# A change to a kernel

A Trainium2 kernel in Tile. Each change is traced through the code before it is run; then its result is given, and at the end why.

## The inputs

From the reference program:

~~~python
D_MODEL = 1024
BATCH = 1
SEQ = 1024
DEPTH = 1
DEC_BATCH = 1
DEC_SEQ = 32
PAST_LEN = 512
CHUNK = 64
CONV_W = 4
D_LRU = D_MODEL
LRU_HEADS = 8
LRU_BLOCK = D_LRU // LRU_HEADS
LRU_C = 8.0
D_SSD = D_MODEL
SSD_HEADS = 16
SSD_HEAD_DIM = D_SSD // SSD_HEADS
SSD_GROUPS = 2
SSD_HPG = SSD_HEADS // SSD_GROUPS
SSD_STATE = 128
D_XBC = D_SSD + 2 * SSD_GROUPS * SSD_STATE
D_MIX = D_LRU + D_SSD
IN_COLS = 2 * D_LRU + D_XBC + D_SSD + SSD_HEADS
EPS = 1e-6
kernel_name = "hawk_ssd_parallel_streaming_encoder_step"
_drawn_inputs = setup_inputs
def setup_inputs(seed: int = 0) -> dict:
    key = jax.random.key(seed)
    ks = jax.random.split(key, 32)
    nrm = lambda k, s, sc: jax.random.normal(k, s, jnp.float32) * sc
    a0 = jax.random.uniform(ks[20], (DEPTH, D_LRU), jnp.float32, 0.9, 0.999)
    dt0 = jnp.exp(jax.random.uniform(ks[21], (DEPTH, SSD_HEADS), jnp.float32,
                                     np.log(1e-3), np.log(1e-1)))
    return {
        'x_prompt': nrm(ks[0], (BATCH, SEQ, D_MODEL), 1.0),
        'x_sample': nrm(ks[1], (DEC_BATCH, DEC_SEQ, D_MODEL), 1.0),
        'c_prompt': nrm(ks[2], (BATCH, D_MODEL), 1.0),
        'c_sample': nrm(ks[3], (DEC_BATCH, D_MODEL), 1.0),
        'state_lru_conv': nrm(ks[4], (DEPTH, DEC_BATCH, CONV_W - 1, D_LRU), 1.0),
        'state_lru_h': nrm(ks[5], (DEPTH, DEC_BATCH, D_LRU), 1.0),
        'state_ssd_conv': nrm(ks[6], (DEPTH, DEC_BATCH, CONV_W - 1, D_XBC), 1.0),
        'state_ssd': nrm(ks[7], (DEPTH, DEC_BATCH, SSD_GROUPS, SSD_HPG, SSD_HEAD_DIM, SSD_STATE), 0.1),
        'norm_g': 1.0 + nrm(ks[8], (DEPTH, D_MODEL), 0.02),
        'w_ada': nrm(ks[9], (DEPTH, D_MODEL, 3 * D_MODEL), 0.5 * D_MODEL ** -0.5),
        'b_ada': nrm(ks[10], (DEPTH, 3 * D_MODEL), 0.01),
        'w_in': nrm(ks[11], (DEPTH, D_MODEL, IN_COLS), D_MODEL ** -0.5),
        'lru_conv_w': nrm(ks[12], (DEPTH, CONV_W, D_LRU), CONV_W ** -0.5),
        'lru_conv_b': nrm(ks[13], (DEPTH, D_LRU), 0.01),
        'lru_w_a': nrm(ks[14], (DEPTH, LRU_HEADS, LRU_BLOCK, LRU_BLOCK), LRU_BLOCK ** -0.5),
        'lru_b_a': nrm(ks[15], (DEPTH, D_LRU), 0.01),
        'lru_w_x': nrm(ks[16], (DEPTH, LRU_HEADS, LRU_BLOCK, LRU_BLOCK), LRU_BLOCK ** -0.5),
        'lru_b_x': nrm(ks[17], (DEPTH, D_LRU), 0.01),
        'lru_lambda': jnp.log(a0) - jnp.log1p(-a0),
        'ssd_conv_w': nrm(ks[18], (DEPTH, CONV_W, D_XBC), CONV_W ** -0.5),
        'ssd_conv_b': nrm(ks[19], (DEPTH, D_XBC), 0.01),
        'ssd_dt_bias': dt0 + jnp.log(-jnp.expm1(-dt0)),
        'ssd_a_log': jnp.log(jax.random.uniform(ks[22], (DEPTH, SSD_HEADS), jnp.float32, 1.0, 16.0)),
        'ssd_d': 1.0 + nrm(ks[23], (DEPTH, SSD_HEADS), 0.1),
        'ssd_norm_g': 1.0 + nrm(ks[24], (DEPTH, D_SSD), 0.02),
        'w_out': nrm(ks[25], (DEPTH, D_MIX, D_MODEL), D_MIX ** -0.5),
        'final_norm_g': 1.0 + nrm(ks[26], (D_MODEL,), 0.02),
    }
def setup_inputs(seed=0):
    import zlib
    import numpy as np
    out = dict(_drawn_inputs(seed))
    spreads = {}
    factors = {'lru_b_a': 26.518,
     'lru_b_x': 8.0,
     'ssd_conv_b': 3.297,
     'ssd_d': 8.0,
     'ssd_norm_g': 27.243,
     'final_norm_g': 7.664}
    for name, (base, spread) in spreads.items():
        noise = np.random.default_rng([zlib.crc32(name.encode()), seed]).standard_normal(out[name].shape)
        drawn = base * np.exp(spread * noise) if base else spread * noise
        out[name] = __import__('jax').numpy.asarray(drawn.astype(out[name].dtype))
    for name, factor in factors.items():
        out[name] = (out[name] * factor).astype(out[name].dtype)
    return out
~~~

## The kernel

This version passes the check below. Parts that the changes do not touch are left out, as marked.

~~~python
from contextlib import ExitStack
import concourse.bass as bass
import concourse.tile as tile
from concourse import mybir
from concourse._compat import with_exitstack
from concourse.masks import make_identity
F32 = mybir.dt.float32
F32R = mybir.dt.float32r
AF = mybir.ActivationFunctionType
OP = mybir.AluOpType
D = 1024
T = 1024
TS = 32
KT = 8
Q = 128
NCH = 8
TW = 1060
S0 = 1028
HW = 1058
RAW = TW + 3
EPS = 1e-6
BLK = ((0, 384), (384, 384), (768, 290))
OBLK = ((0, 384), (384, 384), (768, 292))
OW = 384
P_NG, P_BADA, P_LCW, P_LCB = 0, 8, 32, 64
P_BA, P_BX, P_LAM = 72, 80, 88
P_SCW, P_SCB, P_SD, P_SNG, P_FG = 96, 144, 156, 164, 172
P_LH, P_LCS, P_SCS = 180, 188, 212
P_DTB, P_ALOG = 248, 264
NPAR = 280
WARM = 8
@with_exitstack
def encoder_step(ctx: ExitStack, tc: tile.TileContext, a, o):
    nc = tc.nc
    PS = bass.MemoryType.PSUM
    left = tc.using_default_side("left")
    ctx.enter_context(left)
    const = ctx.enter_context(tc.tile_pool(name="const", bufs=1))
    wpool = ctx.enter_context(tc.tile_pool(name="wpool", bufs=2))
    psum = ctx.enter_context(tc.tile_pool(name="psum", bufs=4, space=PS))
    dram = ctx.enter_context(tc.tile_pool(name="dram", bufs=1, space=bass.MemoryType.DRAM))
    dma = nc.sync.dma_start
    def pbank(shape, name, tag="g"):
        return psum.tile(shape, F32, name=name, tag=tag)
    cT = const.tile([128, KT, 2], F32, name="cT")
    par = const.tile([128, NPAR], F32, name="par")
    def pc(base, i=0, n=1):
        return par[:, base + i:base + i + n]
    ident = const.tile([128, 128], F32, name="ident")
    ones = const.tile([128, 160], F32, name="ones")
    eps = const.tile([128, 1], F32, name="eps")
    ge = const.tile([128, 128], F32, name="ge")
    sel = const.tile([4, 2], F32, name="sel")
    def fetch_unit(src):
        raw = wpool.tile([128, KT, 128], F32, name="wraw", tag="wraw", bufs=3)
        dma(raw, src)
        return raw
    def split_unit(raw, pool=None, tag="", eng=nc.vector):
        hi = (pool or wpool).tile([128, KT, 128], F32R, name="whi", tag="whi" + tag, bufs=1 if pool else 3)
        nc.scalar.copy(hi, raw)
        lo = (pool or wpool).tile([128, KT, 128], F32R, name="wlo", tag="wlo" + tag, bufs=1 if pool else 3)
        eng.tensor_sub(lo, raw, hi.bitcast(F32))
        return hi, lo
    def load_unit(src):
        return split_unit(fetch_unit(src))
    sc = const.tile([128, KT, 2], F32, name="sc")
    cst = const.tile([128, KT, 4], F32R, name="cst")
    Acol = const.tile([128, KT, 2], F32, name="Acol")
    gate = const.tile([128, KT, 2], F32, name="gate")
    b1 = const.tile([128, KT], F32, name="b1")
    def ada_split(ps, w):
        for kk in range(KT):
            nc.tensor.matmul(ps, lhsT=cst[:, kk, :], rhs=w[0][:, kk, :], start=(kk == 0), stop=False)
            nc.tensor.matmul(ps, lhsT=cst[:, kk, :], rhs=w[1][:, kk, :], start=False, stop=(kk == KT - 1))
    def ada_columns(row, r, k0, n):
        pcol = pbank([128, n, 2], "ada_c")
        for i in range(n):
            nc.tensor.matmul(pcol[:, i, :], lhsT=row[0:r, (k0 + i) * 128:(k0 + i + 1) * 128], rhs=sel[0:r],
                             start=True, stop=True)
        return pcol
    with tc.using_default_side("right"):
        rpool = ctx.enter_context(tc.tile_pool(name="rpool", bufs=1))
    hpool_cm = tc.tile_pool(name="hpool", bufs=1)
    hpool = hpool_cm.__enter__()
    hhi = hpool.tile([128, KT, HW], F32R, name="hhi")
    hlo = hpool.tile([128, KT, HW], F32R, name="hlo")
    cpool_cm = tc.tile_pool(name="cpool", bufs=1)
    cpool = cpool_cm.__enter__()
    st_cm = tc.tile_pool(name="startup", bufs=1)
# ... lines 90 to 92 left out
    xrs = st.tile([128, 9], F32, name="xrs")
    def load_x(i):
        if i < 7:
            xtok[i] = st.tile([128, D], F32, name=f"xtok{i}")
        else:
            xtok[i] = cpool.tile([128, D], F32, name=f"xtok{i}", tag="u", bufs=2)
        dma(xtok[i][0:xtiles[i][1]], xtiles[i][0])
    def stat_x(i):
        r = xtiles[i][1]
        rs = xrs[0:r, i:i + 1]
        junk = cpool.tile([128, D], F32, name="junk", tag="zs", bufs=1)
        nc.scalar.activation(junk[0:r], xtok[i][0:r], AF.Square, accum_out=rs)
        nc.scalar.activation(rs, rs, AF.Sqrt, scale=1.0 / D, bias=eps[0:r])
    def norm_x(i):
        r = xtiles[i][1]
        rs = xrs[0:r, i:i + 1]
        nc.vector.reciprocal(rs, rs)
        nc.vector.tensor_scalar(xtok[i][0:r], xtok[i][0:r], rs, None, op0=OP.mult)
    def h_tile(g, k):
        c0 = BLK[g][0]
# ... lines 113 to 118 left out
        parts = [(0, off, 0)] if g < 2 else [(0, 256, 0), (256, 288, 1)]
        for (s, e, w) in parts:
            sl = slice(c0 + s, c0 + e)
            nc.scalar.activation(hhi[:, k, sl], ps[:, s:e], AF.Copy, scale=Acol[:, k, w:w + 1])
            nc.vector.scalar_tensor_tensor(hlo[:, k, sl], ps[:, s:e], Acol[:, k, w:w + 1],
                                           hhi[:, k, sl].bitcast(F32), op0=OP.mult, op1=OP.subtract)
    def mm_part(out, w, b, kk):
        hi, lo = w
        c0, n = BLK[b]
        hh = hhi[:, kk, c0:c0 + n]
        hl = hlo[:, kk, c0:c0 + n]
        nc.tensor.matmul(out, lhsT=hi[:, kk, :], rhs=hh, start=(kk == 0), stop=False)
        nc.tensor.matmul(out, lhsT=hi[:, kk, :], rhs=hl, start=False, stop=False)
        nc.tensor.matmul(out, lhsT=lo[:, kk, :], rhs=hh, start=False, stop=(kk == KT - 1))
    def mm_block(out, w, b):
        for kk in range(KT):
            mm_part(out, w, b, kk)
    EV = {0: ((0, 384, 0, 0),), 1: ((0, 384, 384, 0),), 2: ((0, 256, 768, 0), (256, 288, S0, 1))}
    def evacuate(dst, off, func, banks, P, order):
        sb = wpool.tile([128, 2], F32, name="sb", tag="sb", bufs=3)
        nc.vector.tensor_copy(sb[0:P], banks[2][0:P, 288:290])
        for b in order:
            for (s, e, d, w) in EV[b]:
                nc.scalar.activation(dst[0:P, off + d:off + d + e - s], banks[b][0:P, s:e], func,
                                     bias=sb[0:P, w:w + 1])
    def project(w, order=(2, 0, 1), banks=None):
        banks = dict(banks or {})
        for b in order:
            if b not in banks:
                banks[b] = pbank([128, BLK[b][1]], f"pj{b}", tag="main")
                mm_block(banks[b], w, b)
        return banks
    wdt = st.tile([128, KT, 16], F32, name="wdt")
    wd = st.tile([128, KT, 48], F32R, name="wd")
    dtp = st.tile([48, TW], F32, name="dtp")
    dsb = st.tile([48, 2], F32, name="dsb")
    srow = st.tile([4, D], F32, name="srow", tag="srow", bufs=1)
    shift = st.tile([128, KT, 2], F32, name="shift")
    bk_b0, bk_b1 = {}, {}
    def dt_part(pd, b, kk):
        c0, n = BLK[b]
        nc.tensor.matmul(pd, lhsT=wd[:, kk, :], rhs=hhi[:, kk, c0:c0 + n], start=(kk == 0), stop=False)
        nc.tensor.matmul(pd, lhsT=wd[:, kk, :], rhs=hlo[:, kk, c0:c0 + n], start=False, stop=(kk == KT - 1))
    def dt_out(pd, b):
        for (s, e, d, w) in EV[b]:
            nc.scalar.copy(dtp[:, d:d + e - s], pd[:, s:e])
    with tc.manual_schedule():
# ... lines 166 to 179 left out
        nc.vector.tensor_scalar(b1, pc(P_BADA, 8, 8), 1.0, None, op0=OP.add)
        def scale_columns(k):
            pcol = ada_columns(srow, 2, k, 4)
            ac = Acol[:, k:k + 4, :]
            nc.vector.tensor_add(ac, pcol, b1[:, k:k + 4, None].to_broadcast([128, 4, 2]))
            nc.vector.tensor_mul(ac, ac, pc(P_NG, k, 4)[:, :, None].to_broadcast([128, 4, 2]))
        for u in range(KT):
            raw = st.tile([128, KT, 128], F32, name="sraw", tag="sraw", bufs=4)
# ... lines 188 to 209 left out
        def sh_fetch():
            if len(shr) < len(seq):
                shr.append(fetch_unit(seq[len(shr)]))
        def sh_split(u):
            q = u if u < 5 else u + 1
            shw[u] = split_unit(shr[q], eng=nc.gpsimd if u % 3 == 0 else nc.vector)
            sh_fetch()
        def sh_mm(u):
            shp[u] = pbank([4, 128], "ada_s")
            ada_split(shp[u], shw.pop(u))
        def sh_row(u):
            nc.vector.tensor_copy(hrow[:, u * 128:(u + 1) * 128], shp.pop(u))
# ... lines 222 to 242 left out
        hrow = st.tile([4, D], F32, name="hrow", tag="srow", bufs=1)
# ... lines 244 to 296 left out
        for kk in range(KT):
# ... lines 298 to 304 left out
    dtv = const.tile([128, 9, 16], F32, name="dtv")
    nc.gpsimd.memset(dtv, -1.0e4)
    pt = pbank([128, 9, 48], "dtT")
    for c in range(9):
        t0, L = (c * 128, 128) if c < 8 else (S0, TS)
        nc.tensor.transpose(pt[0:L, c, :], dtp[:, t0:t0 + L], ident[0:48, 0:48])
    for (L, c0, n) in ((128, 0, 8), (32, 8, 1)):
# ... lines 312 to 314 left out
    dt_tm = const.tile([128, 9, 16], F32, name="dt_tm")
    w_tm = const.tile([128, 9, 16], F32, name="w_tm")
    dec_bc = const.tile([128, 10, 16], F32, name="dec_bc")
    sp8 = const.tile([128, 8], F32, name="sp8")
    sp8n = const.tile([128, 8], F32, name="sp8n")
    sp16n = const.tile([128, 8], F32, name="sp16n")
    dA_d = dram.tile([16, TW], F32, name="dA_d")
    E_d = dram.tile([16, TW], F32, name="E_d")
    cso = const.tile([128, 20, 2, 3], F32, name="cso")
    def to_raw(banks, unit, state, order=(2, 0, 1)):
        raw = cpool.tile([128, RAW], F32, name="raw", tag="raw", bufs=2)
        nc.gpsimd.memset(raw[:, 0:3], 0.0)
        nc.gpsimd.memset(raw[:, 1027:1028], 0.0)
        nc.gpsimd.tensor_copy(raw[:, 1028:1031], state)
        evacuate(raw, 3, AF.Identity, banks, 128, order)
        nc.gpsimd.tensor_copy(cso[:, unit, 0, :], raw[:, 1024:1027])
        nc.gpsimd.tensor_copy(cso[:, unit, 1, :], raw[:, 1060:1063])
        return raw
    def ssd_raw(banks, t, order=(2, 0, 1)):
        return to_raw(banks, 8 + t, par[:, P_SCS + 3 * t:P_SCS + 3 * t + 3], order)
    def lru_raw(banks, t):
        return to_raw(banks, t, par[:, P_LCS + 3 * t:P_LCS + 3 * t + 3])
    def conv(raw, wcol, bcol):
        u = cpool.tile([128, TW], F32, name="u", tag="u", bufs=2)
        nc.scalar.activation(u, raw[:, 3:3 + TW], AF.Identity, scale=wcol(3), bias=bcol)
        for k in range(3):
            nc.vector.scalar_tensor_tensor(u, raw[:, k:k + TW], wcol(k), u, op0=OP.mult, op1=OP.add)
        return u
    def ssd_conv(raw, t):
        return conv(raw, lambda k: pc(P_SCW, 12 * k + t), pc(P_SCB, t))
    ss_cm = tc.tile_pool(name="ssdc", bufs=1)
    st_cm.__exit__(None, None, None)
    scn = ss_cm.__enter__()
    CT = scn.tile([128, 2, TW], F32, name="CT")
    CBm = scn.tile([128, 2, TW], F32, name="CBm")
    B_tm = scn.tile([128, 2, 9, 128], F32, name="B_tm")
    mask = scn.tile([128, TW], F32, name="mask")
    nc.gpsimd.memset(mask, 1.0)
    nc.gpsimd.affine_select(out=mask[:, 0:T], in_=mask[:, 0:T], pattern=[[0, 8], [1, 128]],
                            compare_op=OP.is_gt, fill=0.0, base=0, channel_multiplier=-1)
    nc.gpsimd.affine_select(out=mask[:, S0:TW], in_=mask[:, S0:TW], pattern=[[1, 32]],
                            compare_op=OP.is_gt, fill=0.0, base=0, channel_multiplier=-1)
    nc.gpsimd.memset(CBm[:, :, T:TW], 0.0)
    yz_d = dram.tile([8, 128, TW], F32, name="yz_d")
    tw_cm = tc.tile_pool(name="ssdw", bufs=1)
    tw = tw_cm.__enter__()
    def softplus(buf, out, v, w):
        t1, t2, t3 = (buf[:, i * w:(i + 1) * w] for i in range(3))
        nc.scalar.activation(t1, v, AF.Abs)
        nc.scalar.activation(t1, t1, AF.Exp, scale=-1.0)
        nc.vector.tensor_scalar(t2, t1, 2.0, None, op0=OP.add)
        nc.vector.reciprocal(t2, t2)
        nc.vector.tensor_mul(t1, t1, t2)
        nc.vector.tensor_mul(t2, t1, t1)
        nc.vector.tensor_scalar(t3, t2, 1.0 / 17, 1.0 / 15, op0=OP.mult, op1=OP.add)
        for d in (13, 11, 9, 7, 5, 3, 1):
            nc.vector.tensor_mul(t3, t3, t2)
            nc.vector.tensor_scalar(t3, t3, 1.0 / d, None, op0=OP.add)
        nc.vector.scalar_tensor_tensor(t3, t1, 2.0, t3, op0=OP.mult, op1=OP.mult)
        nc.vector.scalar_tensor_tensor(out, v, 0.0, t3, op0=OP.max, op1=OP.add)
    def dt_chain():
        buf = tw.tile([128, TW], F32, name="dtbuf", tag="y", bufs=1)
        flat = [t.rearrange("p c h -> p (c h)") for t in (dt_tm, w_tm, dtv)]
        softplus(buf, flat[0], flat[2], 144)
        nega = buf[:, 0:16]
        nc.scalar.activation(nega, pc(P_ALOG, 0, 16), AF.Exp)
        nc.vector.tensor_scalar(nega, nega, -1.0, None, op0=OP.mult)
        dA = buf[:, 144:288]
        nc.vector.tensor_mul(dA.rearrange("p (c h) -> p c h", h=16), dt_tm, nega[:, None, :].to_broadcast([128, 9, 16]))
        ps = pbank([128, 2, 144], "cs")
        nc.tensor.matmul(ps[:, 0, :], lhsT=ge, rhs=dA, start=True, stop=True)
        nc.tensor.matmul(ps[:, 1, :], lhsT=ones[:, 0:128], rhs=dA, start=True, stop=True)
        Ee = buf[:, 288:432]
        cs = buf[:, 432:576]
# ... lines 389 to 392 left out
        nc.vector.tensor_mul(flat[1], cs, flat[0])
        nc.gpsimd.memset(dec_bc, 0.0)
        nc.scalar.activation(dec_bc[:, 1:8, :].rearrange("p c h -> p (c h)"), ps[:, 1, 16:128], AF.Exp)
        nc.scalar.activation(dec_bc[:, 9, :], ps[:, 1, 128:144], AF.Exp)
        rows = tw.tile([128, TW], F32, name="dtrows", tag="E", bufs=1)
        nc.gpsimd.memset(rows[:, 0:328], 0.0)
        for i, (t, dst) in enumerate(((dA, dA_d), (Ee, E_d))):
            o0 = 164 * i
            pt = pbank([128, 160], "dtT2")
            nc.tensor.transpose(pt[:, 0:128], t[:, 0:128], ident)
            nc.tensor.transpose(pt[0:16, 128:160], t[0:32, 128:144], ident[0:32, 0:32])
            nc.vector.tensor_copy(rows[:, o0:o0 + 128], pt[:, 0:128])
            nc.vector.tensor_copy(rows[0:16, o0 + 132:o0 + 164], pt[0:16, 128:160])
            for c in range(NCH):
                dma(dst[:, c * 128:(c + 1) * 128], rows[c * 16:(c + 1) * 16, o0:o0 + 128])
            dma(dst[:, T:TW], rows[0:16, o0 + 128:o0 + 164])
        lamn = tw.tile([128, 32], F32, name="lamn", tag="lamn", bufs=1)
        nc.vector.tensor_scalar(lamn[:, 0:8], pc(P_LAM, 0, 8), -1.0, None, op0=OP.mult)
        softplus(lamn[:, 8:32], sp8, lamn[:, 0:8], 8)
        nc.vector.tensor_scalar(sp8, sp8, 8.0, None, op0=OP.mult)
        nc.vector.tensor_scalar(sp8n, sp8, -1.0, None, op0=OP.mult)
        nc.vector.tensor_scalar(sp16n, sp8, -2.0, None, op0=OP.mult)
    def chunk_cols(c):
        return (c * Q, Q) if c < NCH else (S0, TS)
    BT = {}
    def b_post(g, banks, order):
        u = ssd_conv(ssd_raw(banks, 8 + g, order), 8 + g)
        bt = tw.tile([128, TW], F32, name="bt", tag="M", bufs=2)
        nc.scalar.activation(bt, u, AF.Silu)
        BT[g] = bt
        for cs_ in (range(0, 4), range(4, 8), range(8, 9)):
            n = len(cs_)
            pt = pbank([128, n, 128], "bT")
            for i, c in enumerate(cs_):
                c0, L = chunk_cols(c)
                nc.tensor.transpose(pt[0:L, i, :], bt[:, c0:c0 + L], ident)
            nc.scalar.copy(B_tm[0:L, g, cs_[0]:cs_[0] + n, :], pt[0:L])
    def c_post(g, banks):
        u = ssd_conv(ssd_raw(banks, 10 + g), 10 + g)
        nc.scalar.activation(CT[:, g, :], u, AF.Silu)
        for cs_ in (range(0, 4), range(4, 8), range(8, 9)):
            n = len(cs_)
            L = chunk_cols(cs_[0])[1]
            pt = pbank([128, n, L], "cb")
            for i, c in enumerate(cs_):
                c0, L = chunk_cols(c)
                nc.tensor.matmul(pt[0:L, i, :], lhsT=BT[g][:, c0:c0 + L], rhs=CT[:, g, c0:c0 + L],
                                 start=True, stop=True)
            c0 = chunk_cols(cs_[0])[0]
            dst = CBm[0:L, g, c0:c0 + n * L].rearrange("p (c l) -> p c l", l=L)
            nc.vector.tensor_mul(dst, pt[0:L], ge[0:L, None, 0:L].to_broadcast([L, n, L]))
    b_post(0, bk_b0, (0, 1, 2))
    b_post(1, project(wB1, (2, 0, 1), bk_b1), (0, 2, 1))
    dt_chain()
    for g in range(2):
        w = load_unit(a["w_in"][26 + g])
        c_post(g, project(w))
    ssqs = {}
    batches = (range(0, 4), range(4, 8), range(8, 9))
    def ssd_chain(j, bx):
        g = j // 4
        E = tw.tile([128, TW], F32, name="E", tag="E", bufs=1)
        for h in range(2):
            dma(E[64 * h:64 * h + 64, :], E_d[2 * j + h:2 * j + h + 1, :].to_broadcast([64, TW]))
        st0 = tw.tile([128, 128], F32, name="st0", tag="st0", bufs=2)
        dma(st0, a["s_ssd"][j])
        Ms = []
        for h in range(2):
            M = tw.tile([128, TW], F32, name="M", tag="M", bufs=2)
            dma(M, dA_d[2 * j + h:2 * j + h + 1, :].to_broadcast([128, TW]))
            nc.vector.tensor_tensor_scan(M, M, mask, 0.0, op0=OP.add, op1=OP.mult)
            nc.scalar.activation(M, M, AF.Exp)
            nc.vector.tensor_mul(M, M, CBm[:, g, :])
            Ms.append(M)
        xs = ssd_conv(bx, j)
        nc.scalar.activation(xs, xs, AF.Silu)
        xdt = tw.tile([128, 9, 2, 64], F32, name="xdt", tag="xdt", bufs=1)
        xw = tw.tile([128, 9, 2, 64], F32, name="xw", tag="xw", bufs=1)
        dS = tw.tile([128, 128, 10], F32, name="dS", tag="dS", bufs=1)
        dk = tw.tile([128, 128, 10], F32, name="dk", tag="dk", bufs=1)
        nc.gpsimd.tensor_copy(dS[:, :, 8], st0)
        nc.scalar.copy(dk.rearrange("p (h q) c -> p h q c", h=2),
                       dec_bc[:, :, 2 * j:2 * j + 2].rearrange("p c h -> p h c")[:, :, None, :]
                       .to_broadcast([128, 2, 64, 10]))
        for cs_ in batches:
            n = len(cs_)
            c0 = cs_[0]
            pt = pbank([128, n, 2, 64], "xsT")
            for i, c in enumerate(cs_):
                t0, L = chunk_cols(c)
                nc.tensor.transpose(pt[0:L, i].rearrange("p h q -> p (h q)"), xs[:, t0:t0 + L], ident)
            for (dst, tab) in ((xdt, dt_tm), (xw, w_tm)):
                nc.vector.tensor_mul(dst[0:L, c0:c0 + n], pt[0:L],
                                     tab[0:L, c0:c0 + n, 2 * j:2 * j + 2, None].to_broadcast([L, n, 2, 64]))
            pd = pbank([128, n, 128], "dS")
            for i, c in enumerate(cs_):
                nc.tensor.matmul(pd[:, i, :], lhsT=B_tm[0:L, g, c, :],
                                 rhs=xw[0:L, c].rearrange("p h q -> p (h q)"), start=True, stop=True)
            e0 = c0 if c0 < 8 else 9
            nc.scalar.copy(dS[:, :, e0:e0 + n].rearrange("p q c -> p c q"), pd)
        stt = dS
        nc.vector.tensor_tensor_scan(stt.rearrange("p q c -> p (q c)"), dk.rearrange("p q c -> p (q c)"),
                                     dS.rearrange("p q c -> p (q c)"), 0.0, op0=OP.mult, op1=OP.add)
        sfin = tw.tile([128, 2, 128], F32, name="sfin", tag="sfin", bufs=2)
        nc.gpsimd.tensor_copy(sfin[:, 0, :], stt[:, :, 7])
        nc.gpsimd.tensor_copy(sfin[:, 1, :], stt[:, :, 9])
        dma(o["new_ssd"][j], sfin)
        return xs, xdt, stt, Ms, E
    def ssd_out(j, xs, xdt, stt, Ms, E):
        g = j // 4
        y = tw.tile([128, TW], F32, name="y", tag="y", bufs=1)
        nc.gpsimd.memset(y[:, T:S0], 0.0)
        for cs_ in batches:
            t0, L = chunk_cols(cs_[0])
            n = len(cs_)
            yd = pbank([128, n, L], "yd")
            for i, c in enumerate(cs_):
                c0, L = chunk_cols(c)
                for h in range(2):
                    nc.tensor.matmul(yd[64 * h:64 * h + 64, i, :], lhsT=xdt[0:L, c, h, :],
                                     rhs=Ms[h][0:L, c0:c0 + L], start=True, stop=True)
            sl = slice(t0, t0 + n * L)
            nc.vector.scalar_tensor_tensor(y[:, sl], xs[:, sl], pc(P_SD, j), yd.rearrange("p c l -> p (c l)"),
                                           op0=OP.mult, op1=OP.add)
            prev = [c for c in cs_ if c > 0]
            yo = pbank([128, len(prev), L], "yo")
            for i, c in enumerate(prev):
                c0, L = chunk_cols(c)
                e = c - 1 if c < 8 else 8
                nc.tensor.matmul(yo[:, i, :], lhsT=stt[:, :, e], rhs=CT[:, g, c0:c0 + L], start=True, stop=True)
            sl = slice(chunk_cols(prev[0])[0], t0 + n * L)
            yf = yo.rearrange("p c l -> p (c l)")
            nc.vector.tensor_mul(yf, yf, E[:, sl])
            nc.vector.tensor_add(y[:, sl], y[:, sl], yf)
        return y
    def ssd_z(bz):
        zs = cpool.tile([128, TW], F32, name="zs", tag="zs", bufs=1)
        nc.gpsimd.memset(zs[:, T:S0], 0.0)
        evacuate(zs, 0, AF.Silu, bz, 128, (2, 0, 1))
        return zs
    def ssd_gate(j, y, zs):
        g = j // 4
        nc.vector.tensor_mul(y, y, zs)
        dma(yz_d[j], y)
        if j % 4 == 0:
            ssqs[g] = rpool.tile([128, TW], F32, name="ssq", tag="ssq", bufs=1)
            nc.scalar.activation(ssqs[g], y, AF.Square)
        else:
            nc.scalar.activation(zs, y, AF.Square)
            nc.vector.tensor_add(ssqs[g], ssqs[g], zs)
    rstd_d = dram.tile([2, TW], F32, name="rstd_d")
    def group_rstd(g):
        r1 = cpool.tile([1, TW], F32, name="r1", tag="zs", bufs=1)
        for (c0, n) in OBLK:
            ps = pbank([1, n], "gs")
            nc.tensor.matmul(ps, lhsT=ones[:, 0:1], rhs=ssqs[g][:, c0:c0 + n], start=True, stop=True)
            nc.scalar.activation(r1[:, c0:c0 + n], ps, AF.Sqrt, scale=1.0 / 512, bias=eps[0:1])
        s1 = dram.tile([1, TW], F32, name=f"std_d{g}")
        dma(s1, r1)
        q = cpool.tile([106, 10], F32, name="q10", tag="q10", bufs=1)
        dma(q, s1.rearrange("u (p f) -> (u p) f", f=10))
        nc.vector.reciprocal(q, q)
        dma(rstd_d[g:g + 1, :].rearrange("u (p f) -> (u p) f", f=10), q)
    gate_rows = {}
    def gate_row(k):
        ps = pbank([4, 128], "ada_s")
        ada_split(ps, load_unit(a["w_ada"][16 + k]))
        gate_rows[k] = wpool.tile([4, 128], F32, name="ada_row", tag="ada_row", bufs=2)
        nc.vector.tensor_copy(gate_rows[k], ps)
    def gate_column(k):
        pcol = ada_columns(gate_rows.pop(k), 4, 0, 1)
        nc.vector.tensor_scalar(gate[:, k, :], pcol[:, 0, :], pc(P_BADA, 16 + k), None, op0=OP.add)
    bx = ssd_raw(project(load_unit(a["w_in"][16])), 0)
    for j in range(8):
        parts = ssd_chain(j, bx)
        if j == 5:
            group_rstd(0)
        if j:
            ssd_gate(j - 1, y, zs)
        y = ssd_out(j, *parts)
        if j:
            gate_column(j - 1)
        bx = project(load_unit(a["w_in"][17 + j if j < 7 else 0]))
        bx = ssd_raw(bx, j + 1) if j < 7 else lru_raw(bx, 0)
        zs = ssd_z(project(load_unit(a["w_in"][28 + j])))
        gate_row(j)
    ssd_gate(7, y, zs)
    tw_cm.__exit__(None, None, None)
    ss_cm.__exit__(None, None, None)
    with tc.using_default_side("right"):
        ypool = ctx.enter_context(tc.tile_pool(name="ypool", bufs=1))
        y_lru = ypool.tile([128, KT, TW], F32, name="y_lru")
    nh = const.tile([128, 2, 8], F32, name="nh")
    lr_cm = tc.tile_pool(name="lru", bufs=1)
    lr = lr_cm.__enter__()
    LB = ((0, 354), (354, 354), (708, 352))
    def lru_chain(j, bx):
        wg = lr.tile([128, 256], F32, name="wg", tag="wg", bufs=1)
        dma(wg, a["w_gates"][j])
        gh = lr.tile([128, 256], F32R, name="gh", tag="gh", bufs=1)
        nc.scalar.copy(gh, wg)
        gl = lr.tile([128, 256], F32R, name="gl", tag="gl", bufs=1)
        nc.vector.tensor_sub(gl, wg, gh.bitcast(F32))
        u = conv(bx, lambda k: pc(P_LCW, 8 * k + j), pc(P_LCB, j))
        uh = lr.tile([128, TW], F32R, name="uh", tag="uh")
        nc.scalar.copy(uh, u)
        ul = lr.tile([128, TW], F32R, name="ul", tag="ul")
        nc.vector.tensor_sub(ul, u, uh.bitcast(F32))
        r = lr.tile([128, TW], F32, name="r", tag="r")
        ig = lr.tile([128, TW], F32, name="ig", tag="ig")
        for (w0, dst, bcol) in ((0, r, pc(P_BA, j)), (128, ig, pc(P_BX, j))):
            for (c0, n) in LB:
                ps = pbank([128, n], "gt")
                nc.tensor.matmul(ps, lhsT=gh[:, w0:w0 + 128], rhs=uh[:, c0:c0 + n], start=True, stop=False)
                nc.tensor.matmul(ps, lhsT=gh[:, w0:w0 + 128], rhs=ul[:, c0:c0 + n], start=False, stop=False)
                nc.tensor.matmul(ps, lhsT=gl[:, w0:w0 + 128], rhs=uh[:, c0:c0 + n], start=False, stop=True)
                nc.scalar.activation(dst[:, c0:c0 + n], ps, AF.Sigmoid, bias=bcol)
        at = lr.tile([128, TW], F32, name="at", tag="at")
        nc.scalar.activation(at, r, AF.Exp, scale=sp8n[:, j:j + 1])
        a2 = lr.tile([128, TW], F32, name="a2", tag="a2")
        nc.scalar.activation(a2, r, AF.Exp, scale=sp16n[:, j:j + 1])
        nc.scalar.activation(r, r, AF.Tanh, scale=sp8[:, j:j + 1])
        nc.vector.scalar_tensor_tensor(r, a2, 1.0, r, op0=OP.add, op1=OP.mult)
        nc.scalar.activation(r, r, AF.Sqrt)
        nc.vector.memset(r[:, 0:1], 1.0)
        nc.vector.tensor_mul(ig, ig, u)
        nc.vector.tensor_mul(ig, ig, r)
        h = lr.tile([128, TW], F32, name="h", tag="h")
        nc.vector.tensor_tensor_scan(h[:, 0:S0], at[:, 0:S0], ig[:, 0:S0], 0.0, op0=OP.mult, op1=OP.add)
        nc.vector.tensor_tensor_scan(h[:, S0:TW], at[:, S0:TW], ig[:, S0:TW], pc(P_LH, j),
                                     op0=OP.mult, op1=OP.add)
        nc.gpsimd.tensor_copy(nh[:, 0, j:j + 1], h[:, 1023:1024])
        nc.gpsimd.tensor_copy(nh[:, 1, j:j + 1], h[:, 1059:1060])
        return h
    for j in range(8):
        h = lru_chain(j, bx)
        if j == 1:
            group_rstd(1)
            gate_column(7)
        if j < 7:
            bx = lru_raw(project(load_unit(a["w_in"][j + 1])), j + 1)
        bg = project(load_unit(a["w_in"][8 + j]))
        yj = y_lru[:, j, :]
        nc.gpsimd.memset(yj[:, T:S0], 0.0)
        evacuate(yj, 0, AF.Silu, bg, 128, (2, 0, 1))
        nc.vector.tensor_mul(yj, yj, h)
    dma(o["new_conv"], cso)
    dma(o["new_h"], nh)
    lr_cm.__exit__(None, None, None)
    cpool_cm.__exit__(None, None, None)
    hpool_cm.__exit__(None, None, None)
    opa = ctx.enter_context(tc.tile_pool(name="opa", bufs=1))
    op = ctx.enter_context(tc.tile_pool(name="outp", bufs=1))
    for bi, (c0, n) in enumerate(OBLK):
        yh, yl = ((opa if bi % 2 == 0 else op).tile([128, 16, OW], F32R, name=f"y{i}", tag=f"y{i}") for i in "hl")
        rb = (ypool if bi == 0 else op).tile([128, 2, OW], F32, name="rb", tag="rb", bufs=1)
        for g in range(2):
            dma(rb[:, g, 0:n], rstd_d[g:g + 1, c0:c0 + n].to_broadcast([128, n]))
        for k in list(range(8, 16)) + list(range(8)):
            if k >= 8:
                src = ypool.tile([128, OW], F32, name="yz", tag="yz", bufs=2)[:, 0:n]
                dma(src, yz_d[k - 8, :, c0:c0 + n])
                nc.vector.scalar_tensor_tensor(src, src, pc(P_SNG, k - 8), rb[:, (k - 8) // 4, 0:n],
                                               op0=OP.mult, op1=OP.mult)
            else:
                src = y_lru[:, k, c0:c0 + n]
            nc.scalar.copy(yh[:, k, 0:n], src)
            eng = nc.gpsimd if bi == 0 and k < 7 else nc.vector
            eng.tensor_sub(yl[:, k, 0:n], src, yh[:, k, 0:n].bitcast(F32))
        ot = op.tile([128, KT, OW], F32, name="ot", tag="ot", bufs=1)
        scr = rpool.tile([128, TW], F32, name="scr", tag="ssq", bufs=1)
        acc = scr[:, 0:OW]
        rs = scr[:, OW:2 * OW]
        def out_mm(ps, w, half, ks):
            for kk in ks:
                k = half * 8 + kk
                first = half == 1 and kk == 0
                last = half == 0 and kk == KT - 1
                nc.tensor.matmul(ps, lhsT=w[0][:, kk, :], rhs=yh[:, k, 0:n], start=first, stop=False)
                nc.tensor.matmul(ps, lhsT=w[0][:, kk, :], rhs=yl[:, k, 0:n], start=False, stop=False)
                nc.tensor.matmul(ps, lhsT=w[1][:, kk, :], rhs=yh[:, k, 0:n], start=False, stop=last)
        def out_post(d, ps):
            xr = op.tile([128, OW], F32, name="xr", tag="xr", bufs=2)
            dma(xr[:, 0:n], a["xT"][d * 128:(d + 1) * 128, c0:c0 + n])
            m = min(n, S0 - c0)
            nc.vector.scalar_tensor_tensor(ot[:, d, 0:m], ps[:, 0:m], gate[:, d, 0:1], xr[:, 0:m],
# ... lines 679 to 684 left out
            else:
                sq = op.tile([128, OW], F32, name="osq", tag="osq", bufs=1)
                nc.scalar.activation(sq[:, 0:n], ot[:, d, 0:n], AF.Square)
                nc.vector.tensor_add(acc[:, 0:n], acc[:, 0:n], sq[:, 0:n])
        d0 = 0
        if bi == 0:
            pss = [pbank([128, n], "mix", tag="main") for d in range(2)]
            for d in range(2):
                out_mm(pss[d], load_unit(a["w_out"][d, 1]), 1, range(KT))
            ws = []
            for d in range(2):
                ws.append(load_unit(a["w_out"][d, 0]))
                out_mm(pss[d], ws[d], 0, range(KT - 1))
            for d in range(2):
                out_mm(pss[d], ws[d], 0, (KT - 1,))
                out_post(d, pss[d])
            d0 = 2
        for d in range(d0, KT):
            ps = pbank([128, n], "mix", tag="main")
            for half in (1, 0):
                out_mm(ps, load_unit(a["w_out"][d, half]), half, range(KT))
            out_post(d, ps)
        ps = pbank([128, n], "fs")
        nc.tensor.matmul(ps, lhsT=ones[:, 0:128], rhs=acc[:, 0:n], start=True, stop=True)
        nc.scalar.activation(rs[:, 0:n], ps, AF.Sqrt, scale=1.0 / D, bias=eps)
        nc.vector.reciprocal(rs[:, 0:n], rs[:, 0:n])
        for d in range(KT):
            nc.vector.scalar_tensor_tensor(ot[:, d, 0:n], ot[:, d, 0:n], pc(P_FG, d), rs[:, 0:n],
                                           op0=OP.mult, op1=OP.mult)
            dma(o["yT"][d * 128:(d + 1) * 128, c0:c0 + n], ot[:, d, 0:n])
_TC = {"schedule_with_timeline_sim": True}
def _lay_out(i):
    import numpy as np
    f = {k: np.asarray(v) for k, v in i.items()}
    a = {}
    def cols(v):
        return v.reshape(-1, 128).T
    def units(w):
        k, n = w.shape
        return w.reshape(k // 1024, 8, 128, n // 128, 128).transpose(3, 0, 2, 1, 4)
    a["cT"] = np.stack([f["c_prompt"][0].reshape(8, 128).T, f["c_sample"][0].reshape(8, 128).T], axis=-1)
    a["par"] = np.concatenate(
        [cols(f["norm_g"][0]), cols(f["b_ada"][0])]
        + [cols(f["lru_conv_w"][0, k]) for k in range(4)]
        + [cols(f[n][0]) for n in ("lru_conv_b", "lru_b_a", "lru_b_x", "lru_lambda")]
        + [cols(f["ssd_conv_w"][0, k]) for k in range(4)]
        + [cols(f["ssd_conv_b"][0]), cols(np.repeat(f["ssd_d"][0], 64)), cols(f["ssd_norm_g"][0]),
           cols(f["final_norm_g"]), cols(f["state_lru_h"][0, 0])]
        + [f["state_lru_conv"][0, 0].reshape(3, 8, 128).transpose(2, 1, 0).reshape(128, 24),
           f["state_ssd_conv"][0, 0].reshape(3, 12, 128).transpose(2, 1, 0).reshape(128, 36),
           np.tile(f["ssd_dt_bias"], (128, 1)), np.tile(f["ssd_a_log"], (128, 1))], axis=1)
    a["x_prompt"] = f["x_prompt"][0]
    a["x_sample"] = f["x_sample"][0]
    xT = np.zeros((1024, TW), f["x_prompt"].dtype)
    xT[:, 0:T] = f["x_prompt"][0].T
    xT[:, S0:TW] = f["x_sample"][0].T
    a["xT"] = xT
    a["w_ada"] = units(f["w_ada"][0])[:, 0]
    a["w_in"] = units(f["w_in"][0][:, 0:4608])[:, 0]
    a["w_dt"] = f["w_in"][0][:, 4608:4624].reshape(8, 128, 16).transpose(1, 0, 2)
    a["w_out"] = units(f["w_out"][0])
    a["w_gates"] = np.concatenate([f["lru_w_a"][0], f["lru_w_x"][0]], axis=-1)
    a["s_ssd"] = f["state_ssd"][0, 0].reshape(8, 128, 128).transpose(0, 2, 1)
    return {k: np.ascontiguousarray(v) for k, v in a.items()}
_OUTS = {"yT": (1024, TW), "new_ssd": (8, 128, 2, 128), "new_conv": (128, 20, 2, 3), "new_h": (128, 2, 8)}
def _unpack(r):
    import numpy as np
    yT, ns, ncv, nh = r["yT"], r["new_ssd"], r["new_conv"], r["new_h"]
    def c(v):
        return np.ascontiguousarray(v)
    out = [c(yT[:, 0:T].T)[None], c(yT[:, S0:TW].T)[None]]
    for s in range(2):
        lc = ncv[:, 0:8, s, :].transpose(2, 1, 0).reshape(1, 1, 3, 1024)
# ... lines 758 to 760 left out
        out += [c(lc), c(lh), c(sc), c(sn)]
    return tuple(out)
def kernel(**inputs):
    import numpy as _np
# ... lines 765 to 767 left out
    from concourse.bass_utils import run_bass_kernel_spmd as _run
    nc = _bacc.Bacc("TRN2", target_bir_lowering=False, num_devices=1)
    arrays, a, o = {}, {}, {}
    for name, v in _lay_out(inputs).items():
        arrays[f"in_{name}_dram"] = v
        a[name] = nc.dram_tensor(f"in_{name}_dram", v.shape, _mybir.dt.from_np(v.dtype), kind="ExternalInput").ap()
    for name, shape in _OUTS.items():
        o[name] = nc.dram_tensor(f"out_{name}_dram", shape, F32, kind="ExternalOutput").ap()
    with _tile.TileContext(nc, **_TC) as tc:
        encoder_step(tc, a, o)
    r = _run(nc, [arrays], core_ids=[0])
    return _unpack({name: _np.asarray(r.results[0][f"out_{name}_dram"]) for name in _OUTS})
~~~

## The check

Each version is built for the chip and then run in the instruction-level simulator with its race detector on. The run must end, and the outputs must be finite and agree with the reference within bounds. A version can fail by a data race, a semaphore race, a deadlock, NaN or inf, wrong values, a read of memory that it has not written, or a refusal by the build. The simulator fills memory that was never written with NaN and refuses most reads of bytes that still belong to an earlier tile. Tile gives a tile its slot at its first write; tiles of one tag take their slots in the order in which the code first writes them, while other ready work may be reordered; a deadlock over slots is found when the kernel is built.

## Change 1, to the kernel above

~~~diff
--- before.py
+++ after.py
@@ -449,25 +449,38 @@
         c_post(g, project(w))
     ssqs = {}
     batches = (range(0, 4), range(4, 8), range(8, 9))
-    def ssd_chain(j, bx):
-        g = j // 4
+    def ssd_decay(j):
         E = tw.tile([128, TW], F32, name="E", tag="E", bufs=1)
         for h in range(2):
             dma(E[64 * h:64 * h + 64, :], E_d[2 * j + h:2 * j + h + 1, :].to_broadcast([64, TW]))
-        st0 = tw.tile([128, 128], F32, name="st0", tag="st0", bufs=2)
-        dma(st0, a["s_ssd"][j])
         Ms = []
         for h in range(2):
             M = tw.tile([128, TW], F32, name="M", tag="M", bufs=2)
             dma(M, dA_d[2 * j + h:2 * j + h + 1, :].to_broadcast([128, TW]))
             nc.vector.tensor_tensor_scan(M, M, mask, 0.0, op0=OP.add, op1=OP.mult)
+            Ms.append(M)
+        for M in Ms:
             nc.scalar.activation(M, M, AF.Exp)
-            nc.vector.tensor_mul(M, M, CBm[:, g, :])
-            Ms.append(M)
-        xs = ssd_conv(bx, j)
-        nc.scalar.activation(xs, xs, AF.Silu)
+            nc.vector.tensor_mul(M, M, CBm[:, j // 4, :])
+        return Ms, E
+    def ssd_tokens(j, xs):
         xdt = tw.tile([128, 9, 2, 64], F32, name="xdt", tag="xdt", bufs=1)
         xw = tw.tile([128, 9, 2, 64], F32, name="xw", tag="xw", bufs=1)
+        for cs_ in batches:
+            n = len(cs_)
+            c0 = cs_[0]
+            pt = pbank([128, n, 2, 64], "xsT")
+            for i, c in enumerate(cs_):
+                t0, L = chunk_cols(c)
+                nc.tensor.transpose(pt[0:L, i].rearrange("p h q -> p (h q)"), xs[:, t0:t0 + L], ident)
+            for (dst, tab) in ((xw, w_tm), (xdt, dt_tm)):
+                nc.vector.tensor_mul(dst[0:L, c0:c0 + n], pt[0:L],
+                                     tab[0:L, c0:c0 + n, 2 * j:2 * j + 2, None].to_broadcast([L, n, 2, 64]))
+        return xdt, xw
+    def ssd_states(j, xw):
+        g = j // 4
+        st0 = tw.tile([128, 128], F32, name="st0", tag="st0", bufs=2)
+        dma(st0, a["s_ssd"][j])
         dS = tw.tile([128, 128, 10], F32, name="dS", tag="dS", bufs=1)
         dk = tw.tile([128, 128, 10], F32, name="dk", tag="dk", bufs=1)
         nc.gpsimd.tensor_copy(dS[:, :, 8], st0)
@@ -476,30 +489,21 @@
                        .to_broadcast([128, 2, 64, 10]))
         for cs_ in batches:
             n = len(cs_)
-            c0 = cs_[0]
-            pt = pbank([128, n, 2, 64], "xsT")
-            for i, c in enumerate(cs_):
-                t0, L = chunk_cols(c)
-                nc.tensor.transpose(pt[0:L, i].rearrange("p h q -> p (h q)"), xs[:, t0:t0 + L], ident)
-            for (dst, tab) in ((xdt, dt_tm), (xw, w_tm)):
-                nc.vector.tensor_mul(dst[0:L, c0:c0 + n], pt[0:L],
-                                     tab[0:L, c0:c0 + n, 2 * j:2 * j + 2, None].to_broadcast([L, n, 2, 64]))
             pd = pbank([128, n, 128], "dS")
             for i, c in enumerate(cs_):
+                L = chunk_cols(c)[1]
                 nc.tensor.matmul(pd[:, i, :], lhsT=B_tm[0:L, g, c, :],
                                  rhs=xw[0:L, c].rearrange("p h q -> p (h q)"), start=True, stop=True)
-            e0 = c0 if c0 < 8 else 9
+            e0 = cs_[0] if cs_[0] < 8 else 9
             nc.scalar.copy(dS[:, :, e0:e0 + n].rearrange("p q c -> p c q"), pd)
-        stt = dS
-        nc.vector.tensor_tensor_scan(stt.rearrange("p q c -> p (q c)"), dk.rearrange("p q c -> p (q c)"),
+        nc.vector.tensor_tensor_scan(dS.rearrange("p q c -> p (q c)"), dk.rearrange("p q c -> p (q c)"),
                                      dS.rearrange("p q c -> p (q c)"), 0.0, op0=OP.mult, op1=OP.add)
         sfin = tw.tile([128, 2, 128], F32, name="sfin", tag="sfin", bufs=2)
-        nc.gpsimd.tensor_copy(sfin[:, 0, :], stt[:, :, 7])
-        nc.gpsimd.tensor_copy(sfin[:, 1, :], stt[:, :, 9])
+        nc.gpsimd.tensor_copy(sfin[:, 0, :], dS[:, :, 7])
+        nc.gpsimd.tensor_copy(sfin[:, 1, :], dS[:, :, 9])
         dma(o["new_ssd"][j], sfin)
-        return xs, xdt, stt, Ms, E
-    def ssd_out(j, xs, xdt, stt, Ms, E):
-        g = j // 4
+        return dS
+    def ssd_diag(j, xs, xdt, Ms):
         y = tw.tile([128, TW], F32, name="y", tag="y", bufs=1)
         nc.gpsimd.memset(y[:, T:S0], 0.0)
         for cs_ in batches:
@@ -514,17 +518,20 @@
             sl = slice(t0, t0 + n * L)
             nc.vector.scalar_tensor_tensor(y[:, sl], xs[:, sl], pc(P_SD, j), yd.rearrange("p c l -> p (c l)"),
                                            op0=OP.mult, op1=OP.add)
+        return y
+    def ssd_off(j, y, stt, E):
+        for cs_ in batches:
             prev = [c for c in cs_ if c > 0]
+            t0, L = chunk_cols(prev[0])
             yo = pbank([128, len(prev), L], "yo")
             for i, c in enumerate(prev):
                 c0, L = chunk_cols(c)
                 e = c - 1 if c < 8 else 8
-                nc.tensor.matmul(yo[:, i, :], lhsT=stt[:, :, e], rhs=CT[:, g, c0:c0 + L], start=True, stop=True)
-            sl = slice(chunk_cols(prev[0])[0], t0 + n * L)
+                nc.tensor.matmul(yo[:, i, :], lhsT=stt[:, :, e], rhs=CT[:, j // 4, c0:c0 + L], start=True, stop=True)
+            sl = slice(t0, t0 + len(prev) * L)
             yf = yo.rearrange("p c l -> p (c l)")
             nc.vector.tensor_mul(yf, yf, E[:, sl])
             nc.vector.tensor_add(y[:, sl], y[:, sl], yf)
-        return y
     def ssd_z(bz):
         zs = cpool.tile([128, TW], F32, name="zs", tag="zs", bufs=1)
         nc.gpsimd.memset(zs[:, T:S0], 0.0)
@@ -562,21 +569,45 @@
     def gate_column(k):
         pcol = ada_columns(gate_rows.pop(k), 4, 0, 1)
         nc.vector.tensor_scalar(gate[:, k, :], pcol[:, 0, :], pc(P_BADA, 16 + k), None, op0=OP.add)
-    bx = ssd_raw(project(load_unit(a["w_in"][16])), 0)
+    def ssd_x(j, raw):
+        u = ssd_conv(raw, j)
+        nc.scalar.activation(u, u, AF.Silu)
+        return u
+    def begin(w, banks, b):
+        banks[b] = pbank([128, BLK[b][1]], f"pj{b}", tag="main")
+        mm_block(banks[b], w, b)
+    xs = ssd_x(0, ssd_raw(project(load_unit(a["w_in"][16])), 0))
+    gate_row(0)
+    xdt, xw = ssd_tokens(0, xs)
+    Ms, E = ssd_decay(0)
+    stt = ssd_states(0, xw)
     for j in range(8):
-        parts = ssd_chain(j, bx)
+        y = ssd_diag(j, xs, xdt, Ms)
+        wx = load_unit(a["w_in"][17 + j if j < 7 else 0])
+        banks = {}
+        begin(wx, banks, 2)
+        ssd_off(j, y, stt, E)
+        banks = project(wx, (2, 0, 1), banks)
+        if j < 7:
+            xs = ssd_x(j + 1, ssd_raw(banks, j + 1))
+        else:
+            bx = lru_raw(banks, 0)
+        wz = load_unit(a["w_in"][28 + j])
+        banks = {}
+        begin(wz, banks, 2)
+        begin(wz, banks, 0)
+        gate_column(j)
+        if j < 7:
+            xdt, xw = ssd_tokens(j + 1, xs)
+        begin(wz, banks, 1)
+        zs = ssd_z(banks)
         if j == 5:
             group_rstd(0)
-        if j:
-            ssd_gate(j - 1, y, zs)
-        y = ssd_out(j, *parts)
-        if j:
-            gate_column(j - 1)
-        bx = project(load_unit(a["w_in"][17 + j if j < 7 else 0]))
-        bx = ssd_raw(bx, j + 1) if j < 7 else lru_raw(bx, 0)
-        zs = ssd_z(project(load_unit(a["w_in"][28 + j])))
-        gate_row(j)
-    ssd_gate(7, y, zs)
+        if j < 7:
+            gate_row(j + 1)
+            Ms, E = ssd_decay(j + 1)
+            stt = ssd_states(j + 1, xw)
+        ssd_gate(j, y, zs)
     tw_cm.__exit__(None, None, None)
     ss_cm.__exit__(None, None, None)
     with tc.using_default_side("right"):
@@ -586,18 +617,20 @@
     lr_cm = tc.tile_pool(name="lru", bufs=1)
     lr = lr_cm.__enter__()
     LB = ((0, 354), (354, 354), (708, 352))
-    def lru_chain(j, bx):
+    def lru_in(j, bx):
+        u = conv(bx, lambda k: pc(P_LCW, 8 * k + j), pc(P_LCB, j))
+        uh = lr.tile([128, TW], F32R, name="uh", tag="uh")
+        nc.scalar.copy(uh, u)
+        ul = lr.tile([128, TW], F32R, name="ul", tag="ul")
+        nc.vector.tensor_sub(ul, u, uh.bitcast(F32))
         wg = lr.tile([128, 256], F32, name="wg", tag="wg", bufs=1)
         dma(wg, a["w_gates"][j])
         gh = lr.tile([128, 256], F32R, name="gh", tag="gh", bufs=1)
         nc.scalar.copy(gh, wg)
         gl = lr.tile([128, 256], F32R, name="gl", tag="gl", bufs=1)
         nc.vector.tensor_sub(gl, wg, gh.bitcast(F32))
-        u = conv(bx, lambda k: pc(P_LCW, 8 * k + j), pc(P_LCB, j))
-        uh = lr.tile([128, TW], F32R, name="uh", tag="uh")
-        nc.scalar.copy(uh, u)
-        ul = lr.tile([128, TW], F32R, name="ul", tag="ul")
-        nc.vector.tensor_sub(ul, u, uh.bitcast(F32))
+        return u, uh, ul, gh, gl
+    def lru_gates(j, u, uh, ul, gh, gl):
         r = lr.tile([128, TW], F32, name="r", tag="r")
         ig = lr.tile([128, TW], F32, name="ig", tag="ig")
         for (w0, dst, bcol) in ((0, r, pc(P_BA, j)), (128, ig, pc(P_BX, j))):
@@ -607,6 +640,8 @@
                 nc.tensor.matmul(ps, lhsT=gh[:, w0:w0 + 128], rhs=ul[:, c0:c0 + n], start=False, stop=False)
                 nc.tensor.matmul(ps, lhsT=gl[:, w0:w0 + 128], rhs=uh[:, c0:c0 + n], start=False, stop=True)
                 nc.scalar.activation(dst[:, c0:c0 + n], ps, AF.Sigmoid, bias=bcol)
+        return r, ig
+    def lru_scan(j, u, r, ig):
         at = lr.tile([128, TW], F32, name="at", tag="at")
         nc.scalar.activation(at, r, AF.Exp, scale=sp8n[:, j:j + 1])
         a2 = lr.tile([128, TW], F32, name="a2", tag="a2")
@@ -624,13 +659,17 @@
         nc.gpsimd.tensor_copy(nh[:, 0, j:j + 1], h[:, 1023:1024])
         nc.gpsimd.tensor_copy(nh[:, 1, j:j + 1], h[:, 1059:1060])
         return h
+    ins = lru_in(0, bx)
     for j in range(8):
-        h = lru_chain(j, bx)
+        gates = lru_gates(j, *ins)
+        u = ins[0]
+        if j < 7:
+            bx = lru_raw(project(load_unit(a["w_in"][j + 1])), j + 1)
+        h = lru_scan(j, u, *gates)
         if j == 1:
             group_rstd(1)
-            gate_column(7)
         if j < 7:
-            bx = lru_raw(project(load_unit(a["w_in"][j + 1])), j + 1)
+            ins = lru_in(j + 1, bx)
         bg = project(load_unit(a["w_in"][8 + j]))
         yj = y_lru[:, j, :]
         nc.gpsimd.memset(yj[:, T:S0], 0.0)
@@ -689,8 +728,10 @@
         d0 = 0
         if bi == 0:
             pss = [pbank([128, n], "mix", tag="main") for d in range(2)]
-            for d in range(2):
-                out_mm(pss[d], load_unit(a["w_out"][d, 1]), 1, range(KT))
+            ws = [load_unit(a["w_out"][d, 1]) for d in range(2)]
+            for kk in range(KT):
+                for d in range(2):
+                    out_mm(pss[d], ws[d], 1, (kk,))
             ws = []
             for d in range(2):
                 ws.append(load_unit(a["w_out"][d, 0]))
~~~

### Trace

1. Hunks in order.
 - `ssd_chain` is split into `ssd_decay` (tags `E`, `M`), `ssd_tokens` (`xdt`, `xw`, PSUM tag `g`), `ssd_states` (`st0`, `dS`, `dk`, `sfin`, PSUM `g`) and `ssd_x` (the conv and Silu, tag `u`). The two exps now follow both mask scans, and `xw` is written before `xdt`.
 - `ssd_out` is split into `ssd_diag` (writes `y`, PSUM `yd`) and `ssd_off` (PSUM `yo`), with a new slice start.
 - The SSD loop is rebuilt. `begin` issues single blocks on PSUM tag `main`; `gate_row`, `gate_column`, `group_rstd(0)` and `ssd_gate` move.
 - `lru_chain` is split into `lru_in`, `lru_gates` and `lru_scan`, and `gate_column(7)` leaves the LRU loop.
 - The output projection interleaves `kk` over two `d` with both units loaded first.

2. `ssd_decay`: does anything read M before it is written? Each M gets its DMA and its scan, and the second loop does exp and multiply on the same two tiles. `M` has 2 slots. The earlier owners are `BT[0]` and `BT[1]`, last read in `c_post`, before the first decay. M of j+1 is written after `ssd_diag(j)` read M of j. Sound.

3. `ssd_tokens` and `ssd_states`: `L` is used per chunk. In batch `range(8, 9)`, L = 32 in both functions, and `L = chunk_cols(c)[1]` supplies the matmul. `e0` gives 0, 4, 9, and `dS[:, :, 8]` comes from st0, so all ten columns are written before the scan. `xdt` and `xw` each have one slot; `xdt` of j is last read in `ssd_diag(j)` and `xw` of j in `ssd_states(j)`, both earlier than `ssd_tokens(j + 1)`. Closed.

4. `ssd_off` slices: the first batch has prev = 1, 2, 3, so t0 = 128 and the slice is 128..512. The second is 512..1024, the last 1028..1060. These equal the old values. The y columns were written in `ssd_diag`.

5. `main` banks (4): x takes pj2, pj0, pj1; z takes pj2 in the fourth, and its pj0 takes the bank of x's pj2, released by the evacuation in `to_raw`, which is earlier in the code. `whi`/`wlo` have 3 slots and at most two units are in use together. `raw` and `u` have 2 slots: xs of j is last read in `ssd_diag(j)`, before xs of j+1 is made. No problem here.

6. `gate_row(0)` stands before the loop and `gate_row(j + 1)` at each end, so `gate_column(j)` pops a key that exists for j = 0..7. `gate[:, 7, :]` is written at j = 7, well before `out_post`.

7. Now `ssqs`. `ssqs[g] = rpool.tile([128, TW], F32, name="ssq", tag="ssq", bufs=1)` happens at j = 0 and j = 4, with one slot. Who releases `ssqs[0]`? Its accessors are the Square at j = 0, the adds at j = 1, 2, 3 and the matmuls `rhs=ssqs[g][:, c0:c0 + n]` of `group_rstd(0)`. The first write of `ssqs[1]` is `nc.scalar.activation(ssqs[g], y, AF.Square)` in `ssd_gate(4, ...)`.
 In the old loop the trip j = 5 ran `group_rstd(0)` and then `ssd_gate(j - 1, ...)`, that is gate 4. The last read of the old sum preceded the new tile's first write in the code.
 In the new loop `ssd_gate(4, y, zs)` stands at the end of trip 4, and `group_rstd(0)` is still under `if j == 5`, near the end of trip 5. So the Square of trip 4 waits for a slot freed only by matmuls a whole trip later.

8. Can those matmuls be moved ahead of the waiting Square? Other ready work may be reordered, so the question is whether they depend on something stuck. Each writes `ps = pbank([1, n], "gs")`, on PSUM tag `g` with 4 banks, where tiles are first written in code order.
 Before the first `gs` in trip 5 come `yd` (3 tiles), `yo` (3), the `ada_c` of `gate_column(5)`, and `xsT` (3).
 The tile `y` of trip 5 has tag `y`, `bufs=1`. Its first write, `nc.gpsimd.memset(y[:, T:S0], 0.0)`, needs y of trip 4 released. An accessor of that y is the very Square into `ssqs[1]`, which is waiting.
 The `yd` tiles are read by `nc.vector.scalar_tensor_tensor(y[:, sl], ...)`, which writes y of trip 5 and so cannot run. Three `yd` tiles hold three `g` banks. The first `yo` can take the fourth, but its consumer ends in `nc.vector.tensor_add(y[:, sl], y[:, sl], yf)`, also stuck. The second `yo` finds no bank, and every later `g` tile, `gs` included, stands behind it.

9. The cycle: `ssqs[1]` first write → release of `ssqs[0]` → `gs` matmuls → `g` banks behind `yo` and `yd` of trip 5 → y of trip 5 → release of y of trip 4 → the Square that writes `ssqs[1]`. Each link is a printed line, and no ordering choice breaks it, because the `g` order and both single slots are fixed.

10. `group_rstd(0)` also writes `r1` on tag `zs`, `bufs=1`, while zs of trip 5 is still to be read by `ssd_gate(5)`. Is that a second cycle? Gate 5 needs y, zs and `ssqs[1]`, not r1, so by itself a reordering could clear it. The old code had the like situation with zs of trip 4. It is not the deciding fault.

11. `group_rstd(1)` in the LRU loop comes after all gates. `lru_in(j + 1)` follows `lru_gates(j)` and `lru_scan(j)`, so the one-slot `uh`, `ul`, `gh`, `gl` have no later readers; u of j is one of two `u` slots. In the output part the interleaved pair of `ws` is used up before the next loads need slots: two units plus one new fit in three, and the fourth waits for matmuls already issued. Start flags stay per bank: kk = 0 of half 1 starts each `pss[d]`. Fine. `_unpack`, `dt_chain`, `h_tile`, `kernel`, `out_post` and `softplus` are partly left out and do not bear on the cycle.

12. Weighing: tags, shapes and buffer counts are unchanged, so no space refusal is in sight, and no unwritten read was found. The cycle at trips 4 and 5 is certain on every schedule and would be met while slots are assigned at build time. The forecast is a deadlock over slots, from `group_rstd(0)` left at j == 5 while `ssd_gate(4)` moved up to the end of trip 4.

Verdict before the run: it deadlocks (chance of passing: 4 in 100).

### Result

The version deadlocked.

~~~text
DeadlockException: Deadlock detected!
Tile y_3114 (needed by I-3115, InstMemset from kernel.py::508) is waiting for a slot of tag 'y' (without tag= or offset=, a tile's tag is its name) of pool 'ssdw' (bufs=1); all of that tag's slots are held by y_2792.
Tile dS_3424 (needed by I-3426, InstTensorCopy from kernel.py::486) is waiting for a slot of tag 'dS' (without tag= or offset=, a tile's tag is its name) of pool 'ssdw' (bufs=1); all of that tag's slots are held by dS_3086.
Tile E_3409 (needed by I-3410, InstDMACopy from kernel.py::455) is waiting for a slot of tag 'E' (without tag= or offset=, a tile's tag is its name) of pool 'ssdw' (bufs=1); all of that tag's slots are held by E_3071.
Tile ssq_3112 (needed by I-3113, InstActivation from kernel.py::546) is waiting for a slot of tag 'ssq' (without tag= or offset=, a tile's tag is its name) of pool 'rpool' (bufs=1); all of that tag's slots are held by ssq_1824.
Tile M_3734 (needed by I-3735, InstDMACopy from kernel.py::459) is waiting for a slot of tag 'M' (without tag= or offset=, a tile's tag is its name) of pool 'ssdw' (bufs=2); all of that tag's slots are held by M_3412, M_3415.
Tile yo_3177 (needed by I-3178, InstMatmult from kernel.py::530) is waiting for a slot of tag 'g' of pool 'psum' (bufs=4); all of that tag's slots are held by yd_3116, yd_3126, yd_3136, yo_3171.
Tile dk_3747 (needed by I-3749, InstTensorCopy from kernel.py::487) is waiting for a slot of tag 'dk' (without tag= or offset=, a tile's tag is its name) of pool 'ssdw' (bufs=1); all of that tag's slots are held by dk_3425.
Tile raw_4144 (needed by I-4145, InstMemset from kernel.py::326) is waiting for a slot of tag 'raw' (without tag= or offset=, a tile's tag is its name) of pool 'cpool' (bufs=2); all of that tag's slots are held by raw_3576, raw_3898.
[cut]
~~~

## Trying a fix

Step 9 already found this fault: `ssq_3112` waits on `ssq_1824`, `y_3114` on `y_2792`, `yo_3177` on the three `yd` and `yo_3171`. The repair must put `group_rstd(0)` before gate 4; after gate 3, both `zs` and `g` follow code order.

~~~diff
--- before.py
+++ after.py
@@ -602,6 +602,4 @@
         begin(wz, banks, 1)
         zs = ssd_z(banks)
-        if j == 5:
-            group_rstd(0)
         if j < 7:
             gate_row(j + 1)
@@ -609,4 +607,6 @@
             stt = ssd_states(j + 1, xw)
         ssd_gate(j, y, zs)
+        if j == 3:
+            group_rstd(0)
     tw_cm.__exit__(None, None, None)
     ss_cm.__exit__(None, None, None)
~~~

After gate 3 the sum of heads 0 to 3 is complete, and zs of trip 3 has no later reader, so `r1` can take the `zs` slot. The three `gs` tiles then precede every `g` tile of trip 4, and `ssqs[0]` is free before gate 4. No tag, shape or count changes. The risk left is a second fault in the rebuilt loops that the deadlock hid; the one-slot tags there have all their readers earlier in the code. Chance of passing: 88 in 100.

The patched version passed the check.

The run confirms the patched order in the simulator; the patched version was not run on a chip. It cures the fault and gives up only the later place of `group_rstd(0)` in trip 5. Two wordings need correcting. "heads 0 to 3" should be trips 0 to 3, heads 0 to 7. "must put" is too strong: a second `ssq` slot would also cut the circle, space permitting.

## Why change 1 failed

The rule is that a tile's slot is free only after the previous tile's last use, and tiles of one tag are first written in code order. It comes from the `bufs` counts in the code and from Tile's slot rule. Before the change, trip 5 ran `group_rstd(0)` just before `ssd_gate(j - 1, y, zs)`, which was gate 4, so the readers of the old sum came first.

On a chip. The build stops while the instructions are being ordered, so no program exists and nothing reaches a chip.

The trace in hindsight. The forecast was right. Steps 7 to 9 decided it and hold: step 7 set the moved gate against the readers left in trip 5, and step 8 named the holders of tags `y` and `g` that the message prints. One detail of step 11 is false: it lists `softplus` among the functions partly left out, but `softplus` is printed whole; nothing rested on it. The result bears out step 8's answer that reordering could not lift the `gs` matmuls past the wait. Step 10's crossing of `r1` with zs of trip 5 on tag `zs` was set aside rather than called a fault. The patched version does not have it, because there `group_rstd(0)` follows `ssd_gate(3)`, the last reader of the earlier zs, and precedes `ssd_z(banks)` of trip 4. No finding rested on a left-out line.

To carry over. When a loop is re-pipelined and a call that first writes a tile moves to an earlier trip, check that the last uses of the tile whose slot it takes still come before it in the code. If they come later, follow their own tags, here PSUM `g` and `y`, to see whether they wait on the moved call.
